# A change to a kernel

A Trainium2 kernel in Tile. Each change is traced through the code before it is run; then its result is given, and at the end why.

## The inputs

From the reference program:

~~~python
D_MODEL = 1024
BATCH = 1
SEQ = 1024
DEPTH = 1
HEAD_DIM = 64
D_ATTN = D_MODEL // 2
D_RWKV = D_MODEL - D_ATTN
D_MIX = D_ATTN + D_RWKV
N_ATTN_HEADS = D_ATTN // HEAD_DIM
N_RWKV_HEADS = D_RWKV // HEAD_DIM
DILATED_BRANCHES = ((128, 1), (512, 4), (2048, 16))
Q_BLOCK = 128
LORA_DECAY = 32
LORA_AAA = 32
LORA_MV = 32
LORA_GATE = 96
D_FF = 4 * D_MODEL
NORM_EPS = 1e-6
GN_EPS = 64e-5
N_SHIFT = 3 * D_RWKV + LORA_DECAY + LORA_AAA + LORA_GATE
N_COLS_FIRST = 3 * D_ATTN + N_SHIFT
N_COLS_REST = N_COLS_FIRST + LORA_MV
kernel_name = "hybrid_dilated_attn_rwkv7_sandwich"
_drawn_inputs = setup_inputs
def setup_inputs(seed: int = 0) -> dict:
    key = jax.random.key(seed)
    ks = iter(jax.random.split(key, 40))
    f32 = jnp.float32
    nrm = lambda shape, scale: jax.random.normal(next(ks), shape, f32) * scale
    gain = lambda shape: 1.0 + nrm(shape, 0.05)
    L1 = DEPTH - 1
    return {
        "x": nrm((BATCH, SEQ, D_MODEL), 1.0),
        "norm_mix_pre": gain((DEPTH, D_MODEL)),
        "norm_mix_post": gain((DEPTH, D_MODEL)),
        "norm_ffn_pre": gain((DEPTH, D_MODEL)),
        "norm_ffn_post": gain((DEPTH, D_MODEL)),
        "w_in_first": nrm((D_MODEL, N_COLS_FIRST), D_MODEL ** -0.5),
        "w_in_rest": nrm((L1, D_MODEL, N_COLS_REST), D_MODEL ** -0.5),
        "mu_shift": jax.random.uniform(next(ks), (DEPTH, N_SHIFT), f32),
        "mu_shift_mv": jax.random.uniform(next(ks), (L1, LORA_MV), f32),
        "attn_out_gain": gain((DEPTH, D_ATTN)),
        "decay_w0": jax.random.uniform(next(ks), (DEPTH, D_RWKV), f32, -5.0, 0.0),
        "decay_up": nrm((DEPTH, LORA_DECAY, D_RWKV), 0.5 * LORA_DECAY ** -0.5),
        "aaa_a0": nrm((DEPTH, D_RWKV), 0.1),
        "aaa_up": nrm((DEPTH, LORA_AAA, D_RWKV), 0.5 * LORA_AAA ** -0.5),
        "mv_v0": nrm((L1, D_RWKV), 0.5),
        "mv_up": nrm((L1, LORA_MV, D_RWKV), 0.5 * LORA_MV ** -0.5),
        "gate_up": nrm((DEPTH, LORA_GATE, D_RWKV), LORA_GATE ** -0.5),
        "k_k": 0.85 + nrm((DEPTH, D_RWKV), 0.1),
        "k_a": 1.0 + nrm((DEPTH, D_RWKV), 0.1),
        "r_k": nrm((DEPTH, N_RWKV_HEADS, HEAD_DIM), 0.1),
        "gn_w": gain((DEPTH, D_RWKV)),
        "gn_b": nrm((DEPTH, D_RWKV), 0.02),
        "w_out": nrm((DEPTH, D_MIX, D_MODEL), D_MIX ** -0.5),
        "w_ffn_up": nrm((DEPTH, D_MODEL, D_FF), D_MODEL ** -0.5),
        "w_ffn_down": nrm((DEPTH, D_FF, D_MODEL), D_FF ** -0.5),
    }
def setup_inputs(seed=0):
    import zlib
    import numpy as np
    out = dict(_drawn_inputs(seed))
    spreads = {}
    factors = {'decay_up': 5.252, 'aaa_a0': 3.836, 'gn_w': 3.302, 'gn_b': 8.0}
    for name, (base, spread) in spreads.items():
        noise = np.random.default_rng([zlib.crc32(name.encode()), seed]).standard_normal(out[name].shape)
        drawn = base * np.exp(spread * noise) if base else spread * noise
        out[name] = __import__('jax').numpy.asarray(drawn.astype(out[name].dtype))
    for name, factor in factors.items():
        out[name] = (out[name] * factor).astype(out[name].dtype)
    return out
~~~

## The kernel

This version passes the check below. Parts that the changes do not touch are left out, as marked.

~~~python
import math
import numpy as np
import concourse.bass as bass
import concourse.tile as tile
from concourse import mybir
F32 = mybir.dt.float32
F32R = mybir.dt.float32r
I32 = mybir.dt.int32
AF = mybir.ActivationFunctionType
OP = mybir.AluOpType
AX = mybir.AxisListType
PSUM = bass.MemoryType.PSUM
DRAM = bass.MemoryType.DRAM
P = 128
S = 1024
D = 1024
KB = D // P
# ... lines 18 to 26 left out
WAIT = {'mrg1.0': 26.0, 'mrg1.3': 4.0, 'mrg2.0': 15.5, 'mrg3.0': 19.5, 'vo3_1': 10.5, 'pre1.0': 9.5, 'e0': 14.5, 'mrg0.0': 29.5, 'vo0_1': 18.5, 'pre3.0': 7.0, 'ab0': 13, 'ab1': 5.0, 'norm3': 3, 'norm2': 3.5, 'vo1_0': 6, 'pre0.0': 6.5, 'vo0_0': 13.0, 'mrg1.2': 5.0, 'vo2_1': 9.5, 'pre2.0': 9.0, 'vo1_1': 6.5, 'vo2_0': 8.0, 'vo3_0': 12.0, 'mrg3.1': 3.5, 'e2': 1, 'c2.2': 1, 'pre1.3': 4, 'T4': 1, 'mrg3.3': 1, 'e4': 1.0, 'VU3': 5.5, 'c3.1': 4.0, 'c6.2': 1.5, 'EO1_1': 1, 'PE4': 5.0, 'e1.0': 2.5, 'e5': 2.5, 'pre2': 0, 'EO0_1': 2, 'e6.0': 0, 'VU7': 1.5, 'ab0.0': 1.5, 'T5': 1, 'e7': 6, 'VU1': 5, 'ab5.0': 4, 'e6': 1.0, 'c4.0': 1, 'EO4_0': 11.0, 'e5.0': 0, 'ab2.0': 2.5, 'c1.1': 2.0, 'e3': 1.5, 'EO5_1': 5, 'VU4': 7.5, 'c1.2': 1, 'ab4': 0, 'e7.0': 2.5, 'EO5_0': 2.5, 'c5.2': 1, 'c2.1': 2.5, 'T1': 5, 'ab3': 0, 'pre1': 0, 'pre2.1': 0, 'mrg2.2': 4, 'c0': 4, 'EO2_1': 3, 'e1': 0}
PRI = (300, 600, 3500, 2500)
# ... lines 29 to 31 left out
def hybrid_kernel(tc, x, par, cst, strip, win, wup_lora, gup, gnwb, grow, wout, wup, wdown, out, dbg=None):
    nc = tc.nc
    PE, V, A, G = nc.tensor, nc.vector, nc.scalar, nc.gpsimd
    dbg = dbg or {}
    def mm(o, lhsT, rhs, start=True, stop=True):
        return PE.matmul(o, lhsT, rhs, start=start, stop=stop, skip_group_check=True)
    def mm3(o, lh, ll, rh, rl, start, stop):
        mm(o, lh, rh, start, False)
        mm(o, ll, rh, False, False)
        mm(o, lh, rl, False, stop)
    with (
        tc.tile_pool(name="const", bufs=1) as cp,
        tc.tile_pool(name="stage", bufs=2) as stg,
        tc.tile_pool(name="small", bufs=2) as sm,
        tc.tile_pool(name="psum", bufs=2, space=PSUM) as ps,
        tc.tile_pool(name="dram", bufs=1, space=DRAM) as dp,
        tc.tile_pool(name="top", bufs=1, side="right") as tp,
    ):
# ... lines 50 to 54 left out
        ident = c[:, CC_ID:CC_ID + 128]
        bone = c[:, CC_BONE:CC_BONE + 2]
        mask = c[:, CC_MASK:CC_MASK + 128].rearrange("p (a t) -> p a t", a=2)
        def rsqrt(y, xin, n, nm, tg=""):
# ... lines 59 to 77 left out
            V.tensor_tensor(m, m, v_, OP.mult)
            V.scalar_tensor_tensor(y, m, 1.5, y, OP.add, OP.mult)
        r_d = dp.tile([S, 512], F32, name="r_d")
        a_d = dp.tile([P, 4, S], F32, name="a_d")
        rd_d = dp.tile([4, 4, 2, 2, P], F32, name="rd_d")
        g_d = dp.tile([S, 512], F32, name="g_d")
        x_d = dp.tile([S, D], F32, name="x_d")
        u_d = [dp.tile([P, 16 * 512], F32, name=f"u_d{i}") for i in range(7)]
        t_d = dp.tile([2, 512, S], F32, name="t_d")
# ... lines 87 to 92 stand in the diff
        z_d = [dp.tile([32, 4160], F32, name=f"z_d{i}") for i in range(2)]
        zp_d = dp.tile([8, 64, 2, 4, 2, 64], F32, name="zp_d")
        left = tc.tile_pool(name="hT", bufs=1)
        hpool = left.__enter__()
# ... lines 97 to 103 stand in the diff
            raw = stg.tile([P, KB, P], F32, name=f"wr_{nm}", tag="wr", bufs=3)
            E.dma_start(raw, src)
            hi = stg.tile([P, KB, P], F32R, name=f"wh_{nm}", tag="wh")
            lo = stg.tile([P, KB, P], F32R, name=f"wl_{nm}", tag="wl")
            A.activation(hi, raw, AF.Copy)
            return raw, hi, lo
        wslab = lambda i: win[i].rearrange("p (k m) -> p k m", k=KB)
        def proj_mm(nm, hf, hi, lo):
            pz = ps.tile([P, 512], F32, name=f"z_{nm}_{hf}", tag="z")
            ts = slice(hf * 512, hf * 512 + 512)
# ... lines 114 to 116 left out
        def proj(nm, blk, evac):
            raw, hi, lo = load_w(wslab(blk), nm)
# ... lines 119 to 126 left out
        with tc.tile_pool(name="xin", bufs=1, side="right") as xp:
# ... lines 128 to 133 left out
            def stat_x(u):
                for t in (2 * u, 2 * u + 1):
                    sq = xp.tile([P, D], mybir.dt.bfloat16, name=f"xsq{t}", tag="sq")
# ... lines 137 to 140 left out
            def turn_x(u):
                tt = slice(u * 256, u * 256 + 256)
                for q in range(4):
                    tag = "wwabcyww"[4 * (u % 2) + q]
                    pt = ps.tile([P, 2, 256], F32, name=f"xT{u}_{q}", tag=tag, bufs=2 if tag == "w" else 1)
# ... lines 146 to 178 left out
            def low2(hf):
                pz = ps.tile([P, 512], F32, name=f"z_L2_{hf}", tag="z")
                ts = slice(hf * 512, hf * 512 + 512)
# ... lines 182 to 225 left out
            th = l0.tile([32, S], F32, name="th")
# ... lines 227 to 255 left out
        def lora():
# ... lines 257 to 269 left out
            for b in range(4):
                for q, T_ in ((0, TW), (1, TA)):
# ... lines 272 to 280 left out
                        tl2 = cm
                    out_.append((t_d[q, b * P:(b + 1) * P, :], tl2))
                    if len(out_) > 1:
                        nc.sync.dma_start(*out_.pop(0))
                    yield 0.5, 1.5
            yield 0.0, 3.0
            nc.sync.dma_start(*out_.pop(0))
        def gate():
            for t in range(8):
# ... lines 290 to 296 stand in the diff
        def d_full(d, h):
            v = d[h * 16:h * 16 + 16]
            return bass.AP(tensor=v.tensor, offset=v.offset, ap=[[64, 64], [4160, 16], [1, 64]])
        def d_blk(d):
            v = d[0:32]
            return bass.AP(tensor=v.tensor, offset=v.offset, ap=[[1040, P], [64, 16], [1, 16]])
        R = {}
        own = (slice(0, 64), slice(64, 128))
        lo, hi = own
# ... lines 306 to 308 left out
        def t5(name, tag, bufs=1):
            return R["p"].tile([P, 512], F32, name=name, tag=tag, bufs=bufs)
        def bank(name, tag, shape=(P, 8, 64), bufs=1):
            return ps.tile(list(shape), F32, name=name, tag=tag, bufs=bufs)
        def norms(p):
            pst = bank(f"pst{p}", "a", (P, 512))
            for f in range(2):
                k_ = KR[4 + p, f]
                sq = t5(f"sq{p}_{f}", "Rt", 2)
# ... lines 318 to 331 left out
        def pre_pair(p):
            col = lambda base: pr[:, base + p:base + p + 1]
            PcL, BON, n2, T = R["PcL"], R["BON"], N2.pop(p), IN.pop(p)
# ... lines 335 to 422 left out
        def merge(p):
            N, zd = Ns.pop(p), z_d[p % 2]
            t16 = lambda nm, tag, bufs=1: R["p"].tile([P, 16, 64], F32, name=f"{nm}{p}", tag=tag, bufs=bufs)
            Z, X, W = t16("Z", "Z"), t16("X", "VU"), t16("W", "Zq", 2)
# ... lines 427 to 530 left out
        def unit_c(n):
            T1, T2 = st.pop(n)
            HV = HVs[n]
            Y = Ys[n] = t5(f"Y{n}", "Y", 2)
            for c_ in range(2):
# ... lines 536 to 545 left out
                VU = VUs[n]
# ... lines 547 to 550 left out
                if n < 7 or c_ == 0:
                    dst = HV[lo, 1] if c_ == 0 else HVs[n + 1][lo, 0]
# ... lines 553 to 556 left out
        def unit_g(n):
            if n == 0:
                R["gwb"] = [R["p"].tile([P, 512], F32, name=f"gw{q}", tag=f"gw{q}") for q in range(2)]
                for q in range(2):
                    nc.sync.dma_start(R["gwb"][q], gnwb[q:q + 1, :].to_broadcast([P, 512]))
            ts = slice(n * P, (n + 1) * P)
# ... lines 563 to 566 left out
            Y = Ys.pop(n)
            ysq = t5(f"ysq{n}", "ysq")
            A.activation(ysq, Y, AF.Square)
            vr = sm.tile([P, 8], F32, name=f"vr{n}", tag="vr")
            rs = sm.tile([P, 8], F32, name=f"rs{n}", tag="rs")
            V.tensor_reduce(vr, c8(ysq), axis=AX.X, op=OP.add)
            V.tensor_scalar(vr, vr, 1.0 / DH, GN_EPS, op0=OP.mult, op1=OP.add)
            rsqrt(rs, vr, 8, f"gn{n}", "g")
            V.tensor_tensor(c8(bv), c8(bv), bc(R["BON"][:, n].rearrange("p q h -> p (q h)"), 64), OP.mult)
            V.tensor_tensor(bv, bv, R["gwb"][1], OP.add)
            V.tensor_tensor(c8(Y), c8(Y), bc(rs, 64), OP.mult)
# ... lines 578 to 585 stand in the diff
            pv = bank(f"pv{p}_{hf}", "y")
            for t in range(4):
                PE.transpose(fl(pv[:, 2 * t:2 * t + 2]), zt_[:, t * P:(t + 1) * P], ident)
# ... lines 589 to 596 stand in the diff
            for d, src in ((v_d, vt), (vc_d, vc)):
                nc.sync.dma_start(d[hf * 512:hf * 512 + 512, p * P:(p + 1) * P].rearrange("(t q) m -> q t m", q=P),
                                  src.rearrange("p (t m) -> p t m", t=4))
            yield 0.0, 2.5
# ... lines 601 to 606 stand in the diff
                        last[0] = sm.tile([P, 1], F32, name=f"car_{nm}", tag="carry")
                    shift_evac(zt_, pz, hf, pr[:, PC_MU + i:PC_MU + i + 1], mu1[:, i:i + 1], last[0])
                else:
                    A.activation(zt_, pz, AF.Copy)
                if i < 8:
                    KR[i, hf] = zt_
# ... lines 613 to 619 stand in the diff
                j = next((j for j, t in enumerate(todo) if t[3] is None or t[3] in done), None)
                if j is None:
                    return None
                u = todo.pop(j)
                raw, hi_, lo_ = load_w(wslab(2 + u[1]), u[0], A)
                for q in (slice(0, 4), slice(4, 8)):
                    V.tensor_tensor(lo_[:, q], raw[:, q], hi_[:, q].bitcast(F32), OP.subtract)
                return u, hi_, lo_
            nxt = None
            while todo or nxt:
                nxt = nxt or pick()
                if not nxt:
                    yield None
                    continue
                (nm, i, shift, _), hi_, lo_ = nxt
                nxt = pick()
                ev = proj_spill(nm, i, shift)
                for hf in range(2):
                    pz = ps.tile([P, 512], F32, name=f"z_{nm}_{hf}", tag="z")
                    ts = slice(hf * 512, hf * 512 + 512)
                    for k in range(KB):
                        mm3(pz, hi_[:, k, :], lo_[:, k, :], hT[:, 0, k, ts], hT[:, 1, k, ts], k == 0, k == KB - 1)
# ... lines 642 to 651 stand in the diff
                    if all(x[0] in done for x in map(pre, j[2])):
                        jobs.remove(j)
                        live.append([max([done[x] + d for x, d in map(pre, j[2])] + [0.0]) + WAIT.get(j[0], j[3]), j, None, 0, ()])
                live.sort(key=lambda e: order[e[1][0]])
                for e in live:
                    if e[0] <= now and all(x in done and done[x] + d <= now for x, d in e[4]):
                        if e[2] is None:
                            e[2] = e[1][1]()
                        with tc.high_priority(offset=e[1][4]):
                            got = next(e[2], None)
                        if got is None:
                            done[e[1][0]] = now
                            live.remove(e)
                        else:
                            now += got[0]
                            e[0] = now + WAIT.get(f"{e[1][0]}.{e[3]}", got[1])
                            e[3] += 1
                            if len(got) > 2 and got[2]:
                                done[got[2]] = now
# ... lines 671 to 684 stand in the diff
            R["ctx"] = tc.tile_pool(name="rwkv", bufs=1, side="right")
            R["p"] = R["ctx"].__enter__()
            R["PcL"] = R["p"].tile([64, 16, 4, 2], F32, name="PcL")
            R["BON"] = R["p"].tile([P, 8, 4, 2], F32, name="BON")
            yield 0.0, 0.0
        def open_tr():
            R["TR"] = [trp.tile([P, 2, 4, 2, 2, 64], F32, name=f"TR{i}", tag=f"TR{i}") for i in range(2)]
            for i in range(2):
                G.memset(R["TR"][i][hi].rearrange("p c q h s m -> p (c q h) s m")[:, :, 1, :], 0.0)
            yield 0.0, 0.0
        todo = [(f"{n}{p}", 4 * j + p, True, need if p > 1 else None) for p in range(4)
# ... lines 696 to 699 left out
        jobs = [("lora", lora, [], 8.0, 0), ("open", open_units, ["lora"], 0.0, 0)]
# ... lines 701 to 711 left out
        jobs.append(("tr", open_tr, ["gate"], 0.0, 0))
        vos = [f"vo{p}_{hf}" for p in range(4) for hf in range(2)]
        for n in range(8):
            jobs.append((f"ld{n + 4}", lambda n=n: unit_ld(n), {0: ["pre3", "tr"], 1: ["P0"], 2: ["mrg3"], 3: ["P1"]}.get(n, [f"P{n - 2}"]), 0.0 if n else 3.0, PRI[1]))
            jobs.append((f"zl{n}", lambda n=n: unit_zl(n), [f"e{n - 2}"] if n > 1 else ["mrg3"], 0.0 if n > 1 else 3.0, PRI[1]))
            jobs.append((f"hv{n}", lambda n=n: unit_hv(n), vos + ([f"C{n - 2}"] if n > 1 else ["pre3"]), 1.0, PRI[2]))
            jobs.append((f"vu{n}", lambda n=n: unit_vu(n), vos + ([f"C{n - 2}"] if n > 1 else ["mrg3"]), 1.0, PRI[2]))
            jobs.append((f"ab{n}", lambda n=n: unit_ab(n, st), [f"ld{n + 4}"] + ([f"C{n - 2}"] if n > 1 else []), 0.0, PRI[1]))
            jobs.append((f"e{n}", lambda n=n: unit_e(n, st), [(f"h{n}", 1.0), f"zl{n}"] + ([f"e{n - 1}"] if n else []), 0.0, PRI[1]))
# ... lines 721 to 729 stand in the diff
        w2_ctx = tc.tile_pool(name="w2", bufs=4, side="right")
        w2p = w2_ctx.__enter__()
        at_ctx = tc.tile_pool(name="attn", bufs=2, side="right")
# ... lines 733 to 820 stand in the diff
            nc.sync.dma_start(raw, wout[k * P:(k + 1) * P, :])
            w = WO[k] = pool.tile([P, 2, D], F32R, name=f"WO{k}", tag=tag, bufs=4)
            if k < 4:
                ga = pr[:, PC_GATT + k:PC_GATT + k + 1]
                A.activation(w[:, 0], raw, AF.Copy, scale=ga)
                V.scalar_tensor_tensor(w[:, 1], raw, ga, w[:, 0].bitcast(F32), OP.mult, OP.subtract)
# ... lines 827 to 861 stand in the diff
            mx = stg.tile([P, 2, 4, P], F32R, name=f"mxr{t}", tag="wh")
            A.activation(mx[:, 0], pt, AF.Copy)
            V.tensor_tensor(mx[:, 1], pt, mx[:, 0].bitcast(F32), OP.subtract)
            return mx
        def half_a(t):
            m = mp.tile([P, 4, P], F32, name=f"ma{t}", tag="ma")
            nc.sync.dma_start(m, a_d[:, :, (t ^ 1) * P:(t ^ 1) * P + P])
            mx = stg.tile([P, 2, 4, P], F32R, name=f"mxa{t}", tag="wl")
            A.activation(mx[:, 0], m, AF.Copy)
            V.tensor_tensor(mx[:, 1], m, mx[:, 0].bitcast(F32), OP.subtract)
            return mx
        def half_mm(t, pm, mx, k0, first, last):
            for n in range(2):
                ns = slice(n * 512, n * 512 + 512)
                for k in range(4):
                    w = WO[k0 + k]
                    mm3(pm[n], mx[:, 0, k], mx[:, 1, k], w[:, 0, ns], w[:, 1, ns], first and k == 0, last and k == 3)
        def mix_x1(t, pm, y=None):
            tt = slice(t * P, (t + 1) * P)
            xt = stg.tile([P, D], F32, name=f"xr{t}", tag="wr", bufs=3)
            nc.sync.dma_start(xt, x[tt, :])
            st = sm.tile([P, 8], F32, name=f"st{t}", tag="st", bufs=4)
# ... lines 884 to 890 stand in the diff
                for n in range(2):
                    V.scalar_tensor_tensor(src[n], pm[n], sa[:, 1, t:t + 1], src[n], OP.mult, OP.add)
            for n in range(2):
                A.activation(jm, src[n], AF.Square, accum_out=st[:, 2 + n:3 + n])
            V.tensor_tensor(st[:, 2:3], st[:, 2:3], st[:, 3:4], OP.add)
            if joint:
                V.tensor_tensor(st[:, 2:3], st[:, 2:3], sa[:, 3, t:t + 1], OP.mult)
            rstd1(st[:, 4:5], st[:, 2:3], f"m{t}")
            if joint:
                V.tensor_tensor(st[:, 4:5], st[:, 4:5], sa[:, 1, t:t + 1], OP.mult)
            for n in range(2):
                ns = slice(n * 512, n * 512 + 512)
# ... lines 903 to 912 left out
        def mix_h2(t, yg, between=None):
            h = t // 4
            qs = slice((t % 4) * P, (t % 4 + 1) * P)
            f = lambda z: z[:, :, qs]
            pt = []
            for q in range(2):
                pt.append(ps.tile([P, 4, P], F32, name=f"h2t{t}_{q}", tag="cy"[q], bufs=1))
# ... lines 920 to 923 left out
            if h == 0:
                for q in range(2):
                    last = V.tensor_tensor(HB[q, 0][:, 1, :, qs], pt[q], HB[q, 0].bitcast(F32)[:, 0, :, qs], OP.subtract)
                return last
            B11, B21 = HB[0, 0].bitcast(F32), HB[1, 0].bitcast(F32)
            V.tensor_tensor(f(T1), pt[0], B11[:, 0, :, qs], OP.subtract)
            V.tensor_tensor(f(T1), f(T1), B11[:, 1, :, qs], OP.subtract)
            V.tensor_tensor(f(T2), pt[1], f(T1), OP.subtract)
            if between:
                between()
            V.tensor_tensor(HB[1, 1][:, 1, :, qs], pt[1], HB[1, 1].bitcast(F32)[:, 0, :, qs], OP.subtract)
            V.tensor_tensor(f(T3), f(T2), B11[:, 0, :, qs], OP.subtract)
            V.tensor_tensor(f(T3), f(T3), B11[:, 1, :, qs], OP.subtract)
            V.tensor_tensor(f(T4), B21[:, 0, :, qs], f(T2), OP.subtract)
# ... lines 938 to 952 stand in the diff
        V.tensor_reduce(sa[:, 0, :], pq, axis=AX.X, op=OP.add)
        V.tensor_scalar(sa[:, 0, :], sa[:, 0, :], 1.0 / 512, NORM_EPS, op0=OP.mult, op1=OP.add)
        rsqrt(sa[:, 1, :], sa[:, 0, :], 8, "a", "wa")
        V.tensor_tensor(sa[:, 2, :], sa[:, 0, :], sa[:, 1, :], OP.mult)
        V.tensor_tensor(sa[:, 3, :], sa[:, 1, :], sa[:, 1, :], OP.mult)
        at_ctx.__exit__(None, None, None)
        if "A" in dbg:
            nc.sync.dma_start(dbg["A"], a_d)
        h2_ctx = tc.tile_pool(name="h2", bufs=1, side="right")
        h2p = h2_ctx.__enter__()
        HB = {(q, h): h2p.tile([P, 2, 4, 512], F32R, name=f"HB{q}{h}") for q, h in ((0, 0), (1, 0), (1, 1))}
        T2, T1, T3, T4 = (h2p.tile([P, 4, 512], F32, name=f"T{k}", tag="T", bufs=5) for k in (2, 1, 3, 4))
        ygs = {}
        ax = {0: half_a(ORD[0])}
        pms[0] = pm_new(ORD[0], "ww")
        pms[1] = pm_new(ORD[1], "bc")
        pe_order = tc.manual_schedule(engines={mybir.EngineType.PE})
# ... lines 970 to 987 left out
        def bank(nm, tag):
            return ps.tile([P, 512], F32, name=nm, tag=tag, bufs=2 if tag in "zw" else 1)
        def split_w(raw, nm, E=V, pool=None):
            w = (pool or w2p).tile([P, 2, D], F32R, name=f"wo{nm}", tag="w2" if pool is None else "wx", bufs=4 if pool is None else 3)
# ... lines 992 to 995 left out
        def up_raw(cb, nm):
            raw = stg.tile([P, D], F32, name=f"wr_up{nm}", tag="wr", bufs=3)
# ... lines 998 to 1000 left out
            s21 = stg.tile([P, D], F32, name=f"s21_{j}", tag="wh")
# ... lines 1002 to 1028 left out
        TS = {k: [t] for k, t in ((2, T2), (1, T1), (3, T3), (4, T4))}
        early_, late = slice(0, 384), slice(384, 512)
        for k, v in TS.items():
            v.append(tp.tile([P, 4, 512], F32R, name=f"T{k}h", tag="woA", bufs=4))
            A.activation(v[1][:, :, early_], v[0][:, :, early_], AF.Copy)
        def t_low(k, qs, E):
            raw, hi, lo = TS[k]
            E.tensor_tensor(lo[:, :, qs], raw[:, :, qs], hi.bitcast(F32)[:, :, qs], OP.subtract)
        new_low = lambda k: TS[k].append(h2p.tile([P, 4, 512], F32R, name=f"T{k}l", tag="T", bufs=5))
# ... lines 1038 to 1041 left out
        raw = up_raw(4, "e2")
        W1[2] = [stg.tile([P, D], F32R, name=f"w12{q}", tag=("wh", "wl")[q]) for q in range(2)]
        A.activation(W1[2][0], raw, AF.Copy)
        V.tensor_tensor(W1[2][1], raw, W1[2][0].bitcast(F32), OP.subtract)
        def t2_late():
            A.activation(TS[2][1][:, :, late], T2[:, :, late], AF.Copy)
            t_low(2, late, V)
        mix_h2(ORD[7], ygs.pop(7), t2_late)
        up_first(2, W1[2])
        for k in (1, 3, 4):
            A.activation(TS[k][1][:, :, late], TS[k][0][:, :, late], AF.Copy)
            new_low(k)
# ... lines 1054 to 1059 stand in the diff
            def evac(nm, src, add=None):
                u = fp.tile([P, 512], F32, name=f"u{nm}", tag="uq", bufs=8)
                r = fp.tile([P, 512], F32, name=f"r{nm}", tag="r", bufs=2)
                if add is not None:
                    V.tensor_tensor(u, src, add, OP.add)
                    src = u
                A.activation(r, src, AF.Relu)
                V.scalar_tensor_tensor(u, src, 0.0, r, OP.max, OP.mult)
                return u
            def keep(nm, src):
# ... lines 1070 to 1077 left out
            def up_last(j, ws, c11):
                X = XB[j]
                s2, s1, s3, s4, a22 = ws
                prod(X, s2, HT[2], False)
                Z = bank(f"Z{j}", ZT[j % 2])
# ... lines 1083 to 1092 left out
                S = [fp.tile([P, 512], F32, name=f"S{k}_{j}", tag="uq", bufs=8) for k in (1, 2, 3, 4)]
# ... lines 1094 to 1122 left out
        with tc.tile_pool(name="ffd", bufs=1) as fp:
# ... lines 1124 to 1161 left out
                ur = stg.tile([P, D], F32, name=f"ur{i}_{g}", tag="wr", bufs=3)
# ... lines 1163 to 1276 left out
def kernel(**inputs):
# ... lines 1278 to 1282 left out
    for name in _INS:
        a = np.ascontiguousarray(t[name])
        arrays[f"in_{name}_dram"] = a
        args.append(nc.dram_tensor(f"in_{name}_dram", a.shape, mybir.dt.from_np(a.dtype), kind="ExternalInput").ap())
    args.append(nc.dram_tensor("out_0_dram", (S, D), F32, kind="ExternalOutput").ap())
# ... lines 1288 to 1291 left out
~~~

## The check

Each version is built for the chip and then run in the instruction-level simulator with its race detector on. The run must end, and the outputs must be finite and agree with the reference within bounds. A version can fail by a data race, a semaphore race, a deadlock, NaN or inf, wrong values, a read of memory that it has not written, or a refusal by the build. The simulator fills memory that was never written with NaN and refuses most reads of bytes that still belong to an earlier tile. Tile gives a tile its slot at its first write; tiles of one tag take their slots in the order in which the code first writes them, while other ready work may be reordered; a deadlock over slots is found when the kernel is built.

## Change 1, to the kernel above

~~~diff
--- before.py
+++ after.py
@@ -87,6 +87,7 @@
         zs_d = dp.tile([24, P, S], F32, name="zs_d")
         ar_d = dp.tile([8, P, 2, 4, P], F32, name="ar_d")
         bk_d = dp.tile([8, P, 2, 4, P], F32, name="bk_d")
+        qk_d = dp.tile([8, 2, P, S], F32, name="qk_d")
         v_d = dp.tile([S, 512], F32, name="v_d")
         vc_d = dp.tile([S, 512], F32, name="vc_d")
         n_d = [dp.tile([32, 4160], F32, name=f"n_d{i}") for i in range(2)]
@@ -97,7 +98,7 @@
         hT = hpool.tile([P, 2, KB, S], F32R, name="hT", tag="big")
         ev_ctx = tc.tile_pool(name="ev", bufs=2)
         evp = ev_ctx.__enter__()
-        evb = [3]
+        evb = [4]
         def gcopy(dst, src):
             G.tensor_scalar(dst, src, 1.0, 0.0, op0=OP.mult, op1=OP.add)
         def load_w(src, nm, E=nc.sync):
@@ -290,7 +291,7 @@
                 pg = ps.tile([P, 512], F32, name=f"g{t}", tag="w")
                 tt = slice(t * P, (t + 1) * P)
                 mm3(pg, sgh[:, tt], sgl[:, tt], gh, gl, True, True)
-                go = evp.tile([P, 512], F32, name=f"go{t}", tag="ev", bufs=3)
+                go = evp.tile([P, 512], F32, name=f"go{t}", tag="ev", bufs=4)
                 A.activation(go, pg, AF.Copy)
                 nc.scalar.dma_start(g_d[t * P:(t + 1) * P, :], go)
                 yield 0.7, 0.7
@@ -578,8 +579,9 @@
             V.tensor_tensor(Y, Y, R["gwb"][0], OP.mult)
             V.tensor_tensor(Y, Y, bv, OP.add)
             V.tensor_tensor(Y, Y, gg, OP.mult)
-            yield 0.0, 11.0
-            nc.sync.dma_start(r_d[ts, :], Y)
+            if n < 6:
+                yield 0.0, 11.0
+            (nc.sync if n < 6 else A).dma_start(r_d[ts, :], Y)
             yield 0.0, 0.0
         def v_out(p, hf):
             zt_ = VZ.pop((p, hf))
@@ -589,8 +591,8 @@
             mv = sm.tile([P, 8], F32, name=f"mv{p}_{hf}", tag="mv")
             V.tensor_reduce(mv, pv, axis=AX.X, op=OP.add)
             V.tensor_scalar(mv, mv, 1.0 / DH, None, op0=OP.mult)
-            vt = evp.tile([P, 512], F32, name=f"vt{p}_{hf}", tag="ev", bufs=3)
-            vc = evp.tile([P, 512], F32, name=f"vc{p}_{hf}", tag="ev", bufs=3)
+            vt = evp.tile([P, 512], F32, name=f"vt{p}_{hf}", tag="ev", bufs=4)
+            vc = evp.tile([P, 512], F32, name=f"vc{p}_{hf}", tag="ev", bufs=4)
             A.activation(c8(vt), pv, AF.Copy)
             V.tensor_tensor(c8(vc), pv, bc(mv, 64), OP.subtract)
             yield 0.5, 3.0
@@ -601,6 +603,15 @@
         def proj_spill(nm, i, shift):
             last = [None]
             def ev(hf, pz):
+                hs_ = slice(hf * 512, hf * 512 + 512)
+                if 12 <= i < 20:
+                    sc = -0.125 if i < 16 else 1.0
+                    zh, zl_ = (evp.tile([P, 512], F32R, name=f"ev{c_}_{nm}_{hf}", tag="ev", bufs=evb[0]) for c_ in "hl")
+                    A.activation(zh, pz, AF.Copy, scale=sc)
+                    V.scalar_tensor_tensor(zl_, pz, sc, zh.bitcast(F32), OP.mult, OP.subtract)
+                    for j, t in enumerate((zh, zl_)):
+                        A.dma_start(qk_d[i - 12, j, :, hs_], t.bitcast(F32))
+                    return
                 zt_ = evp.tile([P, 512], F32, name=f"ev_{nm}_{hf}", tag="ev" if i >= 8 else "kr", bufs=evb[0] if i >= 8 else 8)
                 if shift:
                     if hf == 0:
@@ -613,7 +624,7 @@
                 elif i < 12:
                     VZ[i - 8, hf] = zt_
                 else:
-                    A.dma_start(zs_d[i, :, hf * 512:hf * 512 + 512], zt_)
+                    A.dma_start(zs_d[i, :, hs_], zt_)
             return ev
         def slabs(todo, done):
             def pick():
@@ -642,10 +653,10 @@
                         if k == KB - 1:
                             ev(hf, pz)
                         yield 0.7, [f"{nm}_{hf}", nm][:1 + hf] if k == KB - 1 else []
-        def drive(todo, jobs):
-            now, done, live = 0.0, {}, []
+        def drive(jobs, z, done):
+            now, live = 0.0, []
             pre = lambda x: x if isinstance(x, tuple) else (x, 0.0)
-            z = slabs(todo, done)
+            order = {j[0]: i for i, j in enumerate(jobs)}
             jobs = list(jobs)
             while jobs or live:
                 for j in list(jobs):
@@ -671,14 +682,15 @@
                             e[4] = got[3] if len(got) > 3 else ()
                         break
                 else:
-                    step = next(z, None)
-                    if step is None:
+                    step = next(z, "end")
+                    if step == "end" and "z" not in done:
+                        done["z"] = now
+                    elif step in ("end", None):
                         now = min(max([e[0]] + [done[x] + d for x, d in e[4]]) for e in live if all(x in done for x, d in e[4]))
                     else:
                         now += step[0]
                         for nm in step[1]:
                             done[nm] = now
-            return z
         def open_units():
             lp_ctx.__exit__(None, None, None)
             l0_ctx.__exit__(None, None, None)
@@ -721,9 +733,11 @@
             jobs.append((f"c{n}", lambda n=n: unit_c(n), [(f"ab{n}", WAIT.get(f"T{n}", 5.0)), "mrg3", (f"hv{n}", 4.0)] + ([(f"C{n - 1}", WAIT.get(f"H{n}", 1.8))] if n else [])
                          + ([f"g{n - 2}"] if n > 1 else []), 0.0, PRI[2]))
             jobs.append((f"g{n}", lambda n=n: unit_g(n), [f"g{n - 1}", f"c{n - 1}"] if n else ["mrg3"], 0.0, 0))
-        order = {j[0]: i for i, j in enumerate(jobs)}
-        with tc.manual_schedule(engines={mybir.EngineType.PE, mybir.EngineType.SP}):
-            rest = drive(todo, jobs)
+        pe_order = tc.manual_schedule(engines={mybir.EngineType.PE, mybir.EngineType.SP})
+        pe_order.__enter__()
+        done = {}
+        rest = slabs(todo, done)
+        drive(jobs, rest, done)
         R["ctx"].__exit__(None, None, None)
         tr_ctx.__exit__(None, None, None)
         ev_ctx.__exit__(None, None, None)
@@ -733,88 +747,115 @@
         ap_ = evp = at_ctx.__enter__()
         evb[0] = 2
         sa = cp.tile([P, 9, 8], F32, name="sa")[:, 0:4]
-        stripT = ap_.tile([P, S], F32, name="stripT", bufs=1)
-        sqa = ap_.tile([P, S], F32, name="sqa", bufs=1)
-        nc.sync.dma_start(stripT, strip)
-        last_av = [None]
-        def attn_pair(p):
-            Q, K_ = [], []
-            for src, T_, sc in ((12, Q, -0.125), (16, K_, 1.0)):
-                raw = stg.tile([P, S], F32, name=f"{'qk'[src > 12]}r{p}", tag="wr", bufs=3)
-                nc.sync.dma_start(raw, zs_d[src + p])
-                th, tl = (ap_.tile([P, S], F32R, name=f"{'qk'[src > 12]}{c_}{p}", tag=f"{'qk'[src > 12]}{c_}") for c_ in "hl")
-                A.activation(th, raw, AF.Copy, scale=sc)
-                V.scalar_tensor_tensor(tl, raw, sc, th.bitcast(F32), OP.mult, OP.subtract)
-                T_ += [th, tl]
+        aset = {q: ap_ for q in (0, 2)}
+        at, sx, ptt, pot = {}, {}, {}, {}
+        def at_load(p):
+            at[p] = []
+            for h in range(2):
+                t3 = [aset[p].tile([P, S], F32R, name=f"{nm}{p}_{h}", tag=f"{nm}{h}", bufs=1) for nm in ("qs", "kh", "kl")]
+                at[p].append(t3)
+                hs_ = slice(64 * h, 64 * h + 64)
+                for d in range(2):
+                    nc.sync.dma_start(t3[0][own[d]].bitcast(F32), qk_d[p, d, hs_, :])
+                for j in range(2):
+                    for d in range(2):
+                        nc.sync.dma_start(t3[1 + j][own[d]].bitcast(F32), qk_d[4 + p, j, hs_, :])
+            if p == 0:
+                nc.sync.dma_start(stripT, strip)
+            yield 0.0, 0.0
+        def at_vt(p):
             vT = stg.tile([P, S], F32, name=f"vT{p}", tag="wr", bufs=3)
             nc.sync.dma_start(vT, zs_d[20 + p])
-            Vt = ap_.tile([P, 8, P], F32, name=f"Vt{p}", tag="Vt", bufs=1)
+            yield 0.0, 4.5
+            Vt = ap_.tile([P, 8, P], F32, name=f"Vt{p}", tag="Vt", bufs=2)
+            at[p, "v"] = Vt
             for q in range(2):
-                pt = ps.tile([P, 4, P], F32, name=f"vt{p}_{q}", tag="yb"[q], bufs=1)
+                pt = ps.tile([P, 4, P], F32, name=f"vt{p}_{q}", tag="z")
                 for t in range(4):
                     PE.transpose(pt[:, t], vT[:, (4 * q + t) * P:(4 * q + t + 1) * P], ident)
                 A.activation(Vt[:, 4 * q:4 * q + 4, :], pt, AF.Copy)
-            def av(g, PTs, rb):
-                po = ps.tile([P, 512], F32, name=f"po{p}_{g}", tag="by"[g % 2], bufs=1)[:, 0:256]
-                for j in [0, 2 * g + 1] + list(range(1, 2 * g + 1)):
-                    n = 128 if j > 2 * g else 256
-                    for h in range(2):
-                        last_av[0] = mm(po[own[h], 0:n], Vt[:, j, h * 64:h * 64 + 64], PTs[h][:, 256 * j:256 * j + n], j == 0, j == 2 * g or g == 0)
-                cols = slice(256 * g, 256 * g + 256)
-                ao = ap_.tile([P, 512], F32, name=f"ao{p}_{g}", tag="ev")[:, 0:256]
-                V.tensor_tensor(ao, po, rb, OP.mult)
-                nc.sync.dma_start(a_d[:, p, cols], ao)
-                if p == 0:
-                    A.activation(sqa[:, cols], ao, AF.Square)
+                yield 0.45, 0.0
+        def at_s(p, i):
+            w, n = P * (i + 1), 8 * p + i
+            nbk = 1 if w <= 512 else 2
+            sx[n] = [ap_.tile([P, S], F32, name=f"S{p}_{i}_{h}", tag="S", bufs=4) for h in range(2)]
+            mn = [sm.tile([P, 2], F32, name=f"mn{p}_{i}_{h}", tag="mn", bufs=4) for h in range(2)]
+            if i % 2 == 0:
+                at[p, "den", i // 2] = sm.tile([P, 8, 2], F32, name=f"den{p}_{i // 2}", tag="den")[:, 0:2]
+            den = at[p, "den", i // 2]
+            for k in range(nbk):
+                lo_, hi_ = 512 * k, min(w, 512 * k + 512)
+                so = S - w + lo_
+                for h in range(2):
+                    qs, kh, kl = at[p][h]
+                    pS = ps.tile([P, 512], F32, name=f"pS{p}_{i}_{h}_{k}", tag="w")
+                    for q, kk_ in enumerate((kh, kl)):
+                        mm(pS[:, :hi_ - lo_], qs[:, i * P:(i + 1) * P], kk_[:, lo_:hi_], q == 0, q == 1)
+                    V.tensor_tensor_reduce(sx[n][h][:, lo_:hi_], pS[:, :hi_ - lo_], stripT[:, so:so + hi_ - lo_], 1.0,
+                                           3e38 if k == 0 else mn[h][:, 0:1], OP.add, OP.min, accum_out=mn[h][:, k:k + 1])
+                if k < nbk - 1:
+                    yield 0.92, 1.5
+            for h in range(2):
+                A.activation(sx[n][h][:, :w], sx[n][h][:, :w], AF.Exp, scale=-1.0, bias=mn[h][:, nbk - 1:nbk],
+                             accum_out=den[:, h, 1 - i % 2:2 - i % 2])
+            yield 4 * 0.00045 * (hi_ - lo_), 0.0
+        def at_t(p, i):
+            w, n, g = P * (i + 1), 8 * p + i, i // 2
+            nbk = 1 if w <= 512 else 2
+            if i % 2 == 0:
+                ptt[p, g] = [ap_.tile([P, 1920 if g % 2 else 1408], F32, name=f"PT{p}_{g}_{h}", tag=f"PT{g % 2}") for h in range(2)]
+            o = P * (2 * g + 1 - i)
+            for h in range(2):
+                PT = ptt[p, g][h]
+                for k in range(nbk):
+                    nb_ = min(4, i + 1 - 4 * k)
+                    bk_ = k if nbk == 2 else h
+                    pt = ps.tile([P, 4, P], F32, name=f"pT{p}_{i}_{h}_{k}", tag="ac"[bk_], bufs=1)
+                    for j in range(nb_):
+                        PE.transpose(pt[:, j], sx[n][h][:, (4 * k + j) * P:(4 * k + j + 1) * P], ident)
+                    f = (4 * k + nb_ - 1) * 256 + o
+                    dst = PT[:, 4 * k * 256 + o:f + P] if nb_ == 1 else PT.rearrange("p (j c) -> p j c", c=P)[:, (4 * k * 256 + o) // P:f // P + 1:2]
+                    if bk_ == 0:
+                        A.activation(dst, pt[:, 0:nb_], AF.Copy)
+                    else:
+                        V.tensor_copy(dst, pt[:, 0:nb_])
+                if h == 0:
+                    yield 0.105 * (i + 1), max(0.5 + 0.00088 * w, 1.5 if nbk == 2 else 0.0) - 0.105 * (i + 1)
                 else:
-                    sq = ap_.tile([P, 256], F32, name=f"sqa{p}_{g}", tag="sq", bufs=1)
-                    A.activation(sq, ao, AF.Square)
-                    V.tensor_tensor(sqa[:, cols], sqa[:, cols], sq, OP.add)
-            pend = []
-            for g in range(4):
-                PTs = [ap_.tile([P, 1920 if g % 2 else 1408], F32, name=f"PT{p}_{g}_{h}", tag=f"PT{g % 2}") for h in range(2)]
-                den = sm.tile([P, 8, 2], F32, name=f"den{p}_{g}", tag="den")[:, 0:2]
-                for i in (2 * g, 2 * g + 1):
-                    w = P * (i + 1)
-                    nbk = 1 if w <= 512 else 2
-                    Sx = [ap_.tile([P, 512 * nbk], F32, name=f"S{p}_{i}_{h}", tag=f"S{nbk}") for h in range(2)]
-                    mn = [sm.tile([P, 2], F32, name=f"mn{p}_{i}_{h}", tag="mn", bufs=4) for h in range(2)]
-                    for k in range(nbk):
-                        lo_, hi_ = 512 * k, min(w, 512 * k + 512)
-                        so = S - w + lo_
-                        pS = [ps.tile([P, 512], F32, name=f"pS{p}_{i}_{h}_{k}", tag="w") for h in range(2)]
-                        for q, (a_, b_) in enumerate(((1, 0), (0, 0), (0, 1))):
-                            for h in range(2):
-                                mm(pS[h][:, :hi_ - lo_], Q[a_][own[h], i * P:(i + 1) * P], K_[b_][own[h], lo_:hi_], q == 0, q == 2)
-                        for h in range(2):
-                            V.tensor_tensor_reduce(Sx[h][:, lo_:hi_], pS[h][:, :hi_ - lo_], stripT[:, so:so + hi_ - lo_], 1.0,
-                                                   3e38 if k == 0 else mn[h][:, 0:1], OP.add, OP.min,
-                                                   accum_out=mn[h][:, k:k + 1])
-                    for h in range(2):
-                        A.activation(Sx[h][:, :w], Sx[h][:, :w], AF.Exp, scale=-1.0, bias=mn[h][:, nbk - 1:nbk],
-                                     accum_out=den[:, h, 1 - i % 2:2 - i % 2])
-                        o = P * (2 * g + 1 - i)
-                        for k in range(nbk):
-                            nb_ = min(4, i + 1 - 4 * k)
-                            pt = ps.tile([P, 4, P], F32, name=f"pT{p}_{i}_{h}_{k}", tag="ac"[k], bufs=1)
-                            for j in range(nb_):
-                                PE.transpose(pt[:, j], Sx[h][:, (4 * k + j) * P:(4 * k + j + 1) * P], ident)
-                            f = (4 * k + nb_ - 1) * 256 + o
-                            dst = PTs[h][:, 4 * k * 256 + o:f + P] if nb_ == 1 else PTs[h].rearrange("p (j c) -> p j c", c=P)[:, (4 * k * 256 + o) // P:f // P + 1:2]
-                            if k == 0 and (h == 0 or nbk == 2):
-                                A.activation(dst, pt[:, 0:nb_], AF.Copy)
-                            else:
-                                V.tensor_copy(dst, pt[:, 0:nb_])
-                    if i % 2 == 0 and pend:
-                        av(*pend.pop(0))
-                rden = sm.tile([P, 8, 2], F32, name=f"rden{p}_{g}", tag="rden")[:, 0:2]
-                V.reciprocal(rden, den)
-                nc.sync.dma_start(rd_d[p, g].rearrange("h s q -> q h s"), rden)
-                rb = ap_.tile([P, 256], F32, name=f"rb{p}_{g}", tag="rb", bufs=1)
+                    yield 0.105 * (i + 1), 0.0
+            del sx[n]
+        def at_r(p, g):
+            rden = sm.tile([P, 8, 2], F32, name=f"rden{p}_{g}", tag="rden")[:, 0:2]
+            V.reciprocal(rden, at.pop((p, "den", g)))
+            nc.sync.dma_start(rd_d[p, g].rearrange("h s q -> q h s"), rden)
+            yield 0.0, 3.0, None, ((f"V{4 * p + g - 1}", 0.0),) if p or g else ()
+            rb = at[p, "rb", g] = ap_.tile([P, 256], F32, name=f"rb{p}_{g}", tag="rb", bufs=1)
+            for h in range(2):
+                nc.sync.dma_start(rb[own[h]], rd_d[p, g, h:h + 1].rearrange("o s q -> o (s q)").to_broadcast([64, 256]))
+            yield 0.0, 0.0
+        def at_v(p, g):
+            Vt, PTs = at[p, "v"], ptt.pop((p, g))
+            po = ps.tile([P, 512], F32, name=f"po{p}_{g}", tag="by"[g % 2], bufs=1)[:, 0:256]
+            js = [0, 2 * g + 1] + list(range(1, 2 * g + 1))
+            for x, j in enumerate(js):
+                n = 128 if j > 2 * g else 256
                 for h in range(2):
-                    nc.sync.dma_start(rb[own[h]], rd_d[p, g, h:h + 1].rearrange("o s q -> o (s q)").to_broadcast([64, 256]))
-                pend.append((g, PTs, rb))
-            av(*pend.pop(0))
+                    mm(po[own[h], 0:n], Vt[:, j, h * 64:h * 64 + 64], PTs[h][:, 256 * j:256 * j + n], j == 0, j == 2 * g or g == 0)
+                if x == 4 and g == 3:
+                    yield 2.1, 0.0
+            yield 0.47 * (2 * g + 1) + 0.25 - (2.1 if g == 3 else 0.0), 0.6, f"v{4 * p + g}", ((f"R{4 * p + g}", 3.5),)
+            cols = slice(256 * g, 256 * g + 256)
+            ao = ap_.tile([P, 512], F32, name=f"ao{p}_{g}", tag="ev")[:, 0:256]
+            V.tensor_tensor(ao, po, at.pop((p, "rb", g)), OP.mult)
+            if p == 0:
+                A.activation(sqa[:, cols], ao, AF.Square)
+            else:
+                sq = ap_.tile([P, 256], F32, name=f"sqa{p}_{g}", tag="sq", bufs=1)
+                A.activation(sq, ao, AF.Square)
+                V.tensor_tensor(sqa[:, cols], sqa[:, cols], sq, OP.add)
+            yield 0.0, 1.0
+            nc.sync.dma_start(a_d[:, p, cols], ao)
+            yield 0.0, 0.0
         WO = {}
         def load_wo(k, pool, tag):
             raw = stg.tile([P, D], F32, name=f"wo{k}", tag="wr", bufs=3)
@@ -827,35 +868,86 @@
             else:
                 A.activation(w[:, 0], raw, AF.Copy)
                 V.tensor_tensor(w[:, 1], raw, w[:, 0].bitcast(F32), OP.subtract)
-        for p in range(3):
-            with tc.high_priority(offset=PRI[3]):
-                attn_pair(p)
-            if p == 0:
-                for _ in rest:
-                    pass
-            else:
-                load_wo(2 + 2 * p, w2p, "w2")
-                load_wo(3 + 2 * p, w2p, "w2")
-        left.__exit__(None, None, None)
+        def wo_job(k):
+            load_wo(k, w2p if k > 3 else M["tp"], "w2" if k > 3 else "woA")
+            yield 0.0, 0.0
+        ORD = [0, 4, 1, 5, 2, 6, 3, 7]
+        M, part = {}, {}
+        def open_left():
+            left.__exit__(None, None, None)
+            for nm, bufs in (("tcomb", 1), ("mixy", 2), ("attn1", 1)):
+                M[nm] = tc.tile_pool(name=nm, bufs=bufs)
+                M[nm + "_p"] = M[nm].__enter__()
+            M["tp"], M["yp"] = M["tcomb_p"], M["mixy_p"]
+            aset[1] = aset[3] = M["attn1_p"]
+            yield 0.0, 0.0
+        def r_ahead(i):
+            t = ORD[i]
+            m = w2p.tile([P, 512], F32, name=f"mr{t}", tag="mr", bufs=1)
+            nc.sync.dma_start(m, r_d[t * P:(t + 1) * P, :])
+            yield 0.0, 4.5
+            pt = ps.tile([P, 4, P], F32, name=f"mxtr{t}", tag="z")
+            for j in range(4):
+                PE.transpose(pt[:, j], m[:, j * P:(j + 1) * P], ident)
+            mx = stg.tile([P, 2, 4, P], F32R, name=f"mxr{t}", tag="wh")
+            A.activation(mx[:, 0], pt, AF.Copy)
+            V.tensor_tensor(mx[:, 1], pt, mx[:, 0].bitcast(F32), OP.subtract)
+            yield 0.45, 2.5
+            y = part[i] = M["yp"].tile([P, D], F32, name=f"y{t}", tag="y")
+            for n in range(2):
+                ns = slice(n * 512, n * 512 + 512)
+                pm = ps.tile([P, 512], F32, name=f"pm{t}_{n}", tag="z")
+                for k in range(4):
+                    w = WO[4 + k]
+                    mm3(pm, mx[:, 0, k], mx[:, 1, k], w[:, 0, ns], w[:, 1, ns], k == 0, k == 3)
+                    if k % 2 == 1:
+                        if k == 3:
+                            A.activation(y[:, ns], pm, AF.Copy)
+                        yield 1.36, 0.0
+        jobs = [("L0", lambda: at_load(0), [], 0.0, PRI[3])]
+        for n in range(32):
+            p, i = n // 8, n % 8
+            w = P * (i + 1)
+            jobs.append((f"S{n}", lambda p=p, i=i: at_s(p, i), [(f"L{p}", WAIT.get(f"L{p}", 6.0) if i == 0 else 0.0)] + ([(f"S{n - 1}", WAIT.get(f"w{n}", 1.7))] if n else [])
+                         + ([f"T{n - 2}"] if n > 1 else []), 0.0, PRI[3]))
+        jobs.append(("left", open_left, ["z"], 0.0, PRI[3]))
+        for n in range(32):
+            p, i, g = n // 8, n % 8, n % 8 // 2
+            w = P * (i + 1)
+            gi = n // 2
+            jobs.append((f"T{n}", lambda p=p, i=i: at_t(p, i), [(f"S{n}", WAIT.get(f"X{n}", 1.9 + 0.00088 * w))] + ([(f"T{n - 1}", WAIT.get(f"t{n}", 0.8))] if n else [])
+                         + ([f"v{gi - 2}"] if gi > 1 else []), 0.0, PRI[3]))
+            if i % 2 == 1:
+                jobs.append((f"R{gi}", lambda p=p, g=g: at_r(p, g), [(f"S{n}", 3.6 + 0.0018 * w)], 0.0, PRI[3]))
+                jobs.append((f"V{gi}", lambda p=p, g=g: at_v(p, g), [(f"T{n}", WAIT.get(f"V{gi}", 1.3)), f"VT{p}"] + ([f"V{gi - 2}"] if gi > 1 else []), 0.0, PRI[3]))
+            if i == 0:
+                jobs.append((f"VT{p}", lambda p=p: at_vt(p), [f"S{max(n - 3, 0)}"] + ([f"v{4 * p - 5}"] if p > 1 else []), 0.0, PRI[3]))
+            if i == 0 and p:
+                jobs.append((f"L{p}", lambda p=p: at_load(p), ["left"] if p == 1 else [f"S{n - 9}"], 0.0, PRI[3]))
+            if n in (8, 10, 12, 14, 20, 22, 24, 26):
+                k = 4 + (n - 8) // 2 if n < 16 else (n - 20) // 2
+                jobs.append((f"wo{k}", lambda k=k: wo_job(k), [f"S{n}"] + (["left"] if k < 4 else []), 0.0, 0))
+        for i in range(2):
+            jobs.append((f"ra{i}", lambda i=i: r_ahead(i), [("wo7", 6.0), ["S18", "ra0"][i]], 0.0, 0))
+        stripT = ap_.tile([P, S], F32, name="stripT", bufs=1)
+        sqa = ap_.tile([P, S], F32, name="sqa", bufs=1)
+        drive(jobs, rest, {})
+        pe_order.__exit__(None, None, None)
+        M["attn1"].__exit__(None, None, None)
         if "R" in dbg:
             nc.sync.dma_start(dbg["R"], r_d)
-        tp_ctx = tc.tile_pool(name="tcomb", bufs=1)
-        tp = tp_ctx.__enter__()
+        tp, tp_ctx = M["tp"], M["tcomb"]
         mix_ctx = tc.tile_pool(name="mix", bufs=2)
         mp = mix_ctx.__enter__()
-        for k in range(4):
-            load_wo(k, tp, "woA")
         gpM = mp.tile([P, D], F32, name="gpM", bufs=1)
         nc.sync.dma_start(gpM, grow[1:2, :].to_broadcast([P, D]))
         gF = mp.tile([P, D], F32, name="gF", bufs=1)
         nc.sync.dma_start(gF, grow[2:3, :].to_broadcast([P, D]))
         BF = mybir.dt.bfloat16
-        ORD = [0, 4, 1, 5, 2, 6, 3, 7]
-        def half_r(t, tag, scaled=True):
+        def half_r(t, tag):
             m = w2p.tile([P, 512], F32, name=f"mr{t}", tag="mr", bufs=1)
             nc.sync.dma_start(m, r_d[t * P:(t + 1) * P, :])
-            if scaled:
-                A.activation(m, m, AF.Copy, scale=sa[:, 2, t:t + 1])
+            A.activation(m, m, AF.Copy, scale=sa[:, 2, t:t + 1])
             pt = ps.tile([P, 4, P], F32, name=f"mxtr{t}", tag=tag, bufs=2 if tag in "zw" else 1)
             for j in range(4):
                 PE.transpose(pt[:, j], m[:, j * P:(j + 1) * P], ident)
@@ -884,7 +976,7 @@
             jm = mp.tile([P, D], BF, name=f"jm{t}", tag="jh", bufs=1)[:, 0:512]
             joint = y is None
             if joint:
-                y = mp.tile([P, D], F32, name=f"y{t}", tag="y")
+                y = M["yp"].tile([P, D], F32, name=f"y{t}", tag="y")
                 src = pm
             else:
                 src = [y[:, n * 512:n * 512 + 512] for n in range(2)]
@@ -938,15 +1030,7 @@
             V.tensor_tensor(f(T4), B21[:, 1, :, qs], f(T4), OP.add)
         def pm_new(t, tags):
             return [ps.tile([P, 512], F32, name=f"pm{t}_{n}", tag=tags[n], bufs=2 if tags[n] in "zw" else 1) for n in range(2)]
-        with tc.high_priority(offset=PRI[3]):
-            attn_pair(3)
-        rx, part, pms = {0: half_r(ORD[0], "z", False), 1: half_r(ORD[1], "z", False)}, {}, {}
-        for i in range(2):
-            pr_ = pm_new(ORD[i], "zz")
-            half_mm(ORD[i], pr_, rx.pop(i), 4, True, True)
-            part[i] = mp.tile([P, D], F32, name=f"y{ORD[i]}", tag="y")
-            for n in range(2):
-                A.activation(part[i][:, n * 512:n * 512 + 512], pr_[n], AF.Copy)
+        rx, pms = {}, {}
         pq = ps.tile([P, 8, 2], F32, name="pq", tag="a", bufs=1)
         for t in range(8):
             mm(pq[:, t ^ 1], sqa[:, t * P:(t + 1) * P], bone)
@@ -1054,6 +1138,7 @@
             t_low(k, slice(0, 512), V)
         HT = {k: v[1:] for k, v in TS.items()}
         mix_ctx.__exit__(None, None, None)
+        M["mixy"].__exit__(None, None, None)
         if "x1" in dbg:
             nc.sync.dma_start(dbg["x1"], x_d)
         with tc.tile_pool(name="ffn", bufs=1) as fp:
~~~

### Trace

1. Hunks in order.
 - `qk_d` [8,2,P,S] is a new DRAM tile. `evb` goes from 3 to 4, and the `ev` tag in `go`, `vt`, `vc` goes to 4 buffers.
 - `unit_g`: for n = 6 and 7 the pause goes and the store of `r_d` moves to the Activation queue.
 - `proj_spill`: i = 12..19 splits into high and low parts, stored in `qk_d`.
 - `drive`: new signature, and a "z" mark when the slabs end.
 - `manual_schedule` on PE and SP now stays open over attention.
 - `attn_pair` becomes the jobs `at_load`, `at_vt`, `at_s`, `at_t`, `at_r`, `at_v`, with `wo_job`, `open_left`, `r_ahead`.
 - Pools `tcomb`, `mixy`, `attn1` open inside a job; `y` moves to `mixy`; the eager half_r block goes.

2. Score arithmetic. `qs` takes `qk_d[p, 0]` in partitions 0..63 and `qk_d[p, 1]` in 64..127; `kh` holds the high key part in both halves, and `kl` the low part in both. Contracting 128 rows gives (qh+ql)·kh, then (qh+ql)·kl. The old three products are there plus ql·kl. The scale is -0.125 for i = 12..15 and 1.0 for 16..19, as before; `i - 12` gives 0..3 and 4..7, matching `p` and `4 + p`. Each operand is 128 partitions and at most 512 columns, one bank.

3. Spill types. `zh` and `zl_` are F32R, and the DMA moves both sides as F32 views. The Trainium skill's DMA page says that a float32r destination always casts, which only the GpSimd queue can do; the bitcast on each side avoids that. The bytes were rounded when ScalarE and VectorE wrote them. VectorE reads `pz` as its only PSUM tensor. Legal.

4. Does `drive` terminate? In attention L0 has no prerequisite, S0 needs L0, S2 needs S1 and T0, and S8 needs L1, which needs "left", which needs "z". When pair 0 runs out of ready jobs, the else branch keeps stepping `z`. On exhaustion `next(z, "end")` gives "end", `done["z"] = now`, and "left" becomes live. A second "end" advances `now` over live jobs. With `drive(jobs, rest, {})` the slab generator keeps the first dict for its own readiness, and that dict already holds every finished first-phase job. R waits for V of the group before, and V waits for its own R: no cycle.

5. Slots under the interleaving, since PE and SP follow code order.
 - `S`, four buffers: S_n holds two, S_{n-1} two, and T_{n-2} must be done. Middle trip n = 10: S8's tiles were read by T8. Good.
 - `PT0`/`PT1`, two each: T4 (gi = 2) needs `v0`, marked after V0's last matmul. Good; the last, T30 (gi = 15), needs `v13`.
 - `rb`, one: R_g allocates only after V_{g-1} is done, its reader.
 - `Vt`, two: VT2 needs v3, so pair 0 is consumed.
 - `po` on `b`/`y`: V_gi needs V_{gi-2}.
 - `a`, `c`, `w`: each tile is evacuated in the step that fills it.

6. `den` has two buffers, yet no S names an R. Could S4 write a third `den` before R0 reads the first? R0 falls due at S1 + 3.6 + 0.46 = 4.06. S2 starts at +1.7, ends at about 2.4, and T2 is due at 2.4 + 1.9 + 0.34 = 4.6. S4 needs T2. R0 also precedes T2 in `order`. Across pairs, after S15, R7 is due at 5.44, while T16 waits for T15 (2.8 to 5.14) plus 0.8 = 5.94, and S18 needs T16. Wide groups such as S4 take longer still. The read comes first in code.

7. `z`, two buffers. A slab or `r_ahead` holds one `pz` or `pm` across yields, and `at_vt` takes another. Each `at_vt` tile is transposed and evacuated in its own step, so the second slot comes back to the free pool. ra1 needs ra0, so only one `pm` is held. `ev` with two buffers: one held `ao` delays `zl_` until its SP store, which needs nothing later on PE.

8. Key and query buffers. Pairs 0 and 2 use `ap_`, 1 and 3 `attn1`. L2 needs S7, L3 needs S15: the last readers of the old tiles.

9. Who writes `qk_d[0]`, `qk_d[4]` and `zs_d[20]` before L0 and VT0? The old pair 0 also ran before `for _ in rest`, so in the old schedule these slabs were done. The first drive is now shorter by the pauses in g6 and g7, and the deciding order of `todo` is left out. VT1 needs only S5, not "z", and reads `zs_d[21]`; the slab steps before S0 and in the gaps of S0..S5 must have reached `av1` by then. The printed lines do not refute this and do not show a missing write. L1 and L3 are covered by "left"; L2 needs only S7, so like VT1 it is held only by slab progress.

10. Space. Old `ap_`: 32+4+4+8+26+4+4+4+1+1 = 88 KiB. New: qs/kh/kl 24, Vt 8, S 16, PT 26, strip and sqa 8, ev 4, rb and sq 2 = 88 KiB. On the left, hT held 2·8·1024·4 = 64 KiB; `woA` 32, `mixy` 8, `attn1` 24 make 64 KiB. Other tcomb tags cannot be seen. The first-phase growth of `ev` is 2 KiB.

11. Pool nesting. hT is left-top when `open_left` runs, as ev has exited; attn1 exits before mix enters, and mix exits before mixy. Stacked correctly. The closures read `M["tp"]` and `M["yp"]` only after "left": wo0..3 name it, and `r_ahead`, which reads `M["yp"]`, needs wo7, which needs S14 and so "left".

12. `r_ahead` reads r_d rows for t = 0 and 4, stored by units 0 and 4 in the first drive. Its mxr tiles use `wh` after the slabs are over. WO4..7 exist by wo7. The sums land in `part[0]`, `part[1]`, as the removed block did. For units 6 and 7 the Activation-queue store follows the product in code and Tile orders it by tile access. `last_av` goes; a reader of it among the left-out lines cannot be judged.

13. Weighing. The slot orders, arithmetic and pool totals close on printed lines. The riskiest new access is the early read of `zs_d[21]` by VT1, held only by slab progress, with L0's read of `qk_d[0]` next; nothing printed shows either coming too soon, and `drive` fills every idle gap with slab steps. The forecast is a pass, with a read of unwritten DRAM as the main alternative.

Verdict before the run: it passes the check (chance of passing: 66 in 100).

### Result

The version passed the check.

## Why change 1 passed

A near version read memory that it had not written, or went out of bounds:

~~~text
RuntimeError: Attempt to read data for sbuf tensor den0_1_5127 (id: 505) accessed memory that's partially uninitialized
~~~

From that version to this one:

~~~diff
--- before.py
+++ after.py
@@ -782,6 +782,6 @@
             mn = [sm.tile([P, 2], F32, name=f"mn{p}_{i}_{h}", tag="mn", bufs=4) for h in range(2)]
             if i % 2 == 0:
-                at[p, "den"] = sm.tile([P, 8, 2], F32, name=f"den{p}_{i // 2}", tag="den")[:, 0:2]
-            den = at[p, "den"]
+                at[p, "den", i // 2] = sm.tile([P, 8, 2], F32, name=f"den{p}_{i // 2}", tag="den")[:, 0:2]
+            den = at[p, "den", i // 2]
             for k in range(nbk):
                 lo_, hi_ = 512 * k, min(w, 512 * k + 512)
@@ -827,5 +827,5 @@
         def at_r(p, g):
             rden = sm.tile([P, 8, 2], F32, name=f"rden{p}_{g}", tag="rden")[:, 0:2]
-            V.reciprocal(rden, at[p, "den"])
+            V.reciprocal(rden, at.pop((p, "den", g)))
             nc.sync.dma_start(rd_d[p, g].rearrange("h s q -> q h s"), rden)
             yield 0.0, 3.0, None, ((f"V{4 * p + g - 1}", 0.0),) if p or g else ()
~~~

The place most easily broken is the denominator tile. `at_s` for even i allocates `den`; the two strips of a group fill its two columns through `accum_out=den[:, h, 1 - i % 2:2 - i % 2]`; `at_r` takes the reciprocal of both columns later, as a separate job. Job R becomes due `3.6 + 0.0018 * w` after the odd strip, while the next group's even strip may start 1.7 after it, so a new `den` is usually made before R of the old group runs.

This version keys the tile by group: `at[p, "den", i // 2]` is written and `at.pop((p, "den", g))` reads that same one. The tag has two buffers, so both groups' tiles can live at once.

The near version kept one entry, `at[p, "den"]`. S2 overwrote it with `den0_1` before R0 ran, so `V.reciprocal` read `den0_1` when only strip 2's column was written. The message names `den0_1` and partial initialisation; it does not name the instruction, but in the printed code only `at_r` reads `den`, and R1 runs after S3 has filled the other column, so the reader is R0. The deciding rule, that a Python dict entry holds the latest tile made, comes from the code; the refusal of unwritten bytes comes from the message.

On a chip. No chip run of this version is shown, and a pass in the simulator leaves that open.

The trace in hindsight. Step 6 decided it in part: it put R0 after S2 and before S4, but tested only buffer reuse, not which tile the name gives. Its "T2 is due at 2.4 + 1.9 + 0.34 = 4.6" is false: T2 also waits for T1 plus 0.8, and `WAIT.get(j[0], j[3])` in `drive` finds `'T1': 5` and delays T1 by 5. T2 and S4 come later still, so the order that the step concludes holds.

Steps 5 and 7 hold on the printed lines.

Step 9 rested on the left-out `todo`; the pass settles that VT1 and L0 read written DRAM in this schedule. Step 10 could not see other tcomb tags; the build accepted the space.

To carry over. When straight-line code is split into separately scheduled jobs that hand a tile over through a dict, check that the key names the exact group, because a later producer may run before the earlier consumer.
